# A change to a kernel

A Trainium2 kernel in raw Bass for eight cores. Each change is traced through the code before it is run; then its result is given, and at the end why.

## The inputs

From the reference program:

~~~python
D_MODEL = 2048
BATCH = 8
SEQ = 2048
DEPTH = 1
MIX_WIDTH = D_MODEL
POOL_WIDTH = D_MODEL // 2
POOL_WINDOWS = (2, 4, 8, 16)
POOL_GROUP = POOL_WIDTH // len(POOL_WINDOWS)
RET_WIDTH = MIX_WIDTH - POOL_WIDTH
RET_HEADS = 4
RET_HEAD_DIM = RET_WIDTH // RET_HEADS
RET_CHUNK = 128
ROPE_BASE = 10000.0
D_FF = -(-8 * D_MODEL // (3 * 256)) * 256
IN_WIDTH = POOL_WIDTH + 4 * RET_WIDTH
N_MOD = 6
EPS = 1e-6
kernel_name = 'hybrid_pool_retention_encoder_block'
def setup_inputs(seed: int = 0) -> dict:
    key = jax.random.key(seed)
    ks = jax.random.split(key, 20)
    f32 = jnp.float32
    L = DEPTH
    def nrm(k, shape, fan_in):
        return jax.random.normal(k, shape, f32) * (fan_in ** -0.5)
    base = np.log(-np.log(1.0 - 2.0 ** (-5.0 - np.arange(RET_HEADS)))).astype(np.float32)
    return {
        'x': jax.random.normal(ks[0], (BATCH, SEQ, D_MODEL), f32),
        'c': jax.random.normal(ks[1], (BATCH, D_MODEL), f32),
        'w_ada': nrm(ks[2], (L, D_MODEL, N_MOD * D_MODEL), D_MODEL),
        'b_ada': 0.02 * jax.random.normal(ks[3], (L, N_MOD * D_MODEL), f32),
        'norm1_g': 1.0 + 0.02 * jax.random.normal(ks[4], (L, D_MODEL), f32),
        'w_in': nrm(ks[5], (L, D_MODEL, IN_WIDTH), D_MODEL),
        'pool_w': nrm(ks[6], (L, len(POOL_WINDOWS), POOL_GROUP, POOL_GROUP), POOL_GROUP),
        'pool_scale': 1.0 + 0.02 * jax.random.normal(ks[7], (L, POOL_WIDTH), f32),
        'ret_decay_fwd': jnp.asarray(base)[None, :] + 0.05 * jax.random.normal(ks[8], (L, RET_HEADS), f32),
        'ret_decay_bwd': jnp.asarray(base)[None, :] + 0.05 * jax.random.normal(ks[9], (L, RET_HEADS), f32),
        'w_out': nrm(ks[10], (L, MIX_WIDTH, D_MODEL), MIX_WIDTH),
        'norm2_g': 1.0 + 0.02 * jax.random.normal(ks[11], (L, D_MODEL), f32),
        'w_gate': nrm(ks[12], (L, D_MODEL, D_FF), D_MODEL),
        'w_up': nrm(ks[13], (L, D_MODEL, D_FF), D_MODEL),
        'w_down': nrm(ks[14], (L, D_FF, D_MODEL), D_FF),
        'final_g': 1.0 + 0.02 * jax.random.normal(ks[15], (D_MODEL,), f32),
    }
~~~

## The kernel

This version passes the check below. Parts that the changes do not touch are left out, as marked.

~~~python
import numpy as np
import concourse.bass as bass
import concourse.mybir as mybir
from concourse.bass_utils import run_bass_kernel_spmd
F32 = mybir.dt.float32
BF16 = mybir.dt.bfloat16
U8 = mybir.dt.uint8
ALU = mybir.AluOpType
AF = mybir.ActivationFunctionType
AX = mybir.AxisListType
S = 2048
D = 2048
KC = 16
DFF = 5632
NFC = 44
NCH = 16
NH = 4
# ... lines 18 to 23 left out
class Tally:
# ... lines 25 to 34 left out
    def done(self, name, *event, by=1):
        h = self.sem(name)
        self.count[name] = self.count.get(name, 0) + by
        if event:
            if self.final:
                assert self.value[event] == (name, self.count[name]), event
            else:
                assert event not in self.value, event
                self.value[event] = (name, self.count[name])
        return h, by
    def landed(self, name, *event):
        return self.done(name, *event, by=16)
    def at(self, *event):
        if not self.final:
            return None, 1
        name, v = self.value[event]
        return self.handle[name], v
# ... lines 52 to 55 left out
    def wait_ge(self, sem, v):
        if self.top.get(id(sem), 0) < v:
            self.top[id(sem)] = v
            self.e.wait_ge(sem, v)
class Count:
    def wait_ge(self, *a, **k):
        return self
    then_inc = matmul = transpose = activation = tensor_copy = tensor_tensor = tensor_scalar = wait_ge
    scalar_tensor_tensor = reciprocal = reduce_sum = memset = dma_start = wait_ge
class Arena:
# ... lines 66 to 74 left out
    def at(self, off, shape, dtype, parts=128):
        esz = 2 if dtype == BF16 else 4
        ne = int(np.prod(shape))
        assert off + ne * esz <= self.n
        ap = self.t[0:parts, off:off + ne * esz].bitcast(dtype)
        if len(shape) == 2:
            ap = ap.rearrange("p (a b) -> p a b", b=shape[1])
        elif len(shape) == 3:
            ap = ap.rearrange("p (a b c) -> p a b c", b=shape[1], c=shape[2])
        return ap
    def alloc(self, shape, dtype, parts=128):
        esz = 2 if dtype == BF16 else 4
        return self.at(self.take(int(np.prod(shape)) * esz), shape, dtype, parts)
def v256(ap):
    return ap.rearrange("p (a b) -> p a b", b=256)
def v512(ap):
    return ap.rearrange("p (a b) -> p a b", b=512)
# ... lines 92 to 99 stand in the diff
    def __init__(self):
        self.steps = []
        self.freed = {b: None for b in range(8)}
        self.ngrp = 0
        self.grp_of = {}
# ... lines 105 to 108 left out
        self.slab_end = {}
        self.tile_end = {}
        self.late = []
        self.kdt_used = {}
        self.cast_of = {}
# ... lines 114 to 120 stand in the diff
        self.stat_used = {}
# ... lines 122 to 128 left out
    def add(self, *step):
        self.steps.append(step)
    def bank(self, b, *emptied_by):
        prior, self.freed[b] = self.freed[b], emptied_by
        return prior
# ... lines 134 to 138 left out
    def grp(self, key, tile):
        g = self.ngrp
        self.ngrp += 1
        self.slab_end[key] = ("grp", g)
        self.tile_end[tile] = ("grp", g)
        return g, g % 3, self.bank(g % 3, "ev", g)
    def mod_slab(self, v, cb, bank):
        self.add("mod", v, cb, bank, self.bank(bank, "modT", v) if cb == 0 else None)
    def ada_load(self):
# ... lines 148 to 171 stand in the diff
        self.add("xload", m)
    def norm(self, m):
        self.add("nrm", m, *self.stat("xn", m))
    def xtr(self, m):
        if m < NCH:
            self.add("xtr", m, self.bank(4, "hT", m, 0), self.bank(5, "hT", m, 1))
    def norm_ahead(self, m):
        if m < NCH:
            self.norm(m)
            if m + 4 < NCH:
                self.xload(m + 4)
    def prefetch(self, upto):
        while self.nwin < min(upto, len(WIN_ORDER)):
            self.add("winload", self.nwin)
            self.nwin += 1
# ... lines 187 to 194 left out
    def pool_lin(self, gi):
        for tt in range(4):
            k = self.nstg
            self.nstg += 1
            bk = [4 + (2 * (k + 1) + dc) % 4 for dc in range(2)]
# ... lines 200 to 207 left out
    def opening(self):
        self.add("init")
        for cb in range(8):
# ... lines 211 to 223 left out
        self.nmod = 0
        self.prefetch(2)
        self.add("pwload", 3)
        self.add("pwload", 2)
# ... lines 228 to 267 stand in the diff
        order = [(1, fc, tt) for fc in range(2) for tt in range(4)] + [(0, fc, tt) for tt in range(4) for fc in range(2)]
# ... lines 269 to 276 stand in the diff
                next(sa_, None)
            next(tabs, None)
            next(tabs, None)
            if i == 10:
                for _ in tabs:
                    pass
                self.cs_load()
# ... lines 284 to 299 stand in the diff
        self.ncs += 1
    def rope(self, c, h):
        for tt in range(4):
# ... lines 303 to 305 left out
            self.add("ropeA", c, h, tt, i, *self.grp((c, h), tt))
            yield
            self.add("ropeB", c, h, tt, i, *self.grp((c, h), tt))
# ... lines 309 to 317 left out
        for tt in range(4):
# ... lines 319 to 367 left out
    def alternate(self, ga, gb, lead=0, on_first=None):
        for _ in range(lead):
# ... lines 370 to 372 left out
        while live:
            for g in list(live):
                for _ in range(2):
# ... lines 376 to 382 left out
                    yield
    def produce(self, gen, cons, rate):
        acc = 0.0
        while True:
            self.flush()
            try:
                next(gen)
# ... lines 390 to 396 stand in the diff
                acc -= 1.0
                next(cons, None)
    def heads(self):
        def stream_b():
            for gi in (1, 0):
                yield from self.pool_win(gi, 0)
                yield from self.pool_win(gi, 1)
                for _ in range(2):
                    yield
# ... lines 406 to 410 left out
        self.rounds = 0
# ... lines 412 to 414 left out
        for h in range(NH):
            self.prefetch(pos + 3)
# ... lines 417 to 422 left out
            self.prefetch(pos + 5)
            self.ocons = self.outs(h)
# ... lines 425 to 431 stand in the diff
        self.live = True
        def out_round():
            if not self.live:
                return
            self.flush()
            if next(self.ocons, "end") == "end":
                self.live = False
        for i in WO_ORDER:
            self.add("woload", i)
        self.add("ctload", 0)
        self.add("x1load", 0)
        self.add("ctload", 1)
        self.add("x1load", 1)
        self.add("bcast", 2, [(0, self.bank(0, "bc", 2, 0)), (1, self.bank(1, "bc", 2, 1)),
                              (0, self.bank(0, "bc", 2, 2)), (1, self.bank(1, "bc", 2, 3))])
        out_round()
        while self.qdone < 0:
# ... lines 449 to 492 left out
    def gateup(self):
# ... lines 494 to 496 left out
        def lanes():
# ... lines 498 to 505 left out
        for q_, (jp, tt) in enumerate(GU_SEQ):
# ... lines 507 to 518 left out
            sl = []
# ... lines 520 to 542 left out
        for tt in range(4):
# ... lines 544 to 568 left out
def build_nc():
    nc = bass.Bass("TRN2", target_bir_lowering=False)
    def din(name, shape, dt=F32):
        return nc.dram_tensor(name, shape, dt, kind="ExternalInput").ap()
    x = din("x", [S, D])
    cT = din("cT", [128, KC])
    crow = din("crow", [D])
    w_ada = din("w_ada", [48, 128, 4096])
    b_ada = din("b_ada", [128, 6 * KC])
# ... lines 578 to 593 left out
    catT = nc.dram_tensor("catT", [8, 128, KC - 2, 256], BF16).ap()
# ... lines 595 to 598 left out
    ar = Arena(nc, 207 * 1024)
    PS = [nc.alloc_psum_tensor(f"ps{i}", [128, 512], F32) for i in range(8)]
# ... lines 601 to 610 left out
    cact = ar.alloc((KC,), BF16)
    bT = ar.alloc((6, KC), F32)
    modT = ar.alloc((6, KC), F32)
# ... lines 614 to 622 left out
    o_W = [ar.take(8192) for _ in range(3)]
    o_X = ar.take(16384)
    o_hT = ar.take(65536)
    o_KV0 = ar.take(16384)
    o_CS = ar.take(8192)
# ... lines 628 to 636 left out
    LB = (L * 4 + 63) // 64 * 64
    o_up = [o_MISC + i * LB for i in range(4)]
# ... lines 639 to 642 left out
    slab_at = {"W0": o_W[0], "W1": o_W[1], "W2": o_W[2], "A0": o_X, "A1": o_X + 8192, "KVa": o_KV0, "KVb": o_KV0 + 8192}
    slab = {n_: ar.at(o_, (4096,), BF16) for n_, o_ in slab_at.items()}
    SC1 = [ar.at(o_, (4096,), BF16) for o_ in o_up + [o_sa, o_sb, o_po, o_W[2]]]
    c_bc = ar.at(o_X + 12288, (D,), BF16)
    junk = c_bc
# ... lines 648 to 660 stand in the diff
    cm = ar.at(o_CS, (514,), F32)
# ... lines 662 to 672 left out
    retn = [ar.at(o_MISC + 10752 + i * 512, (DH,), BF16) for i in range(2)]
    rstg = [ar.at(o_MISC + 11776 + i * 1024, (2, 256), BF16) for i in range(3)]
    assert o_MISC + 11776 + 3072 <= o_KV1
    b1 = modT[:, 0, :]
    wo = [ar.at(o_, (4096,), BF16) for o_ in (o_W[0], o_W[2], o_W[1], o_KV0 + 8192, o_CS, o_hT, o_hT + 8192, o_hT + 16384)]
    o_x1 = o_hT + 3 * 8192
    x1 = [ar.at(o_x1 + i * 8192, (D,), F32) for i in range(3)]
    g1_bc = ar.at(o_hT + 6 * 8192, (D,), F32)
    ct = [ar.at(o_, (KC - 2, 256), BF16) for o_ in (o_KV0, o_hT + 7 * 8192)]
    tmpA = [ar.at(o_RT + i * 2048, (512,), F32) for i in range(2)]
    h2m = ar.at(o_X + 8192, (KC, 128), BF16)
    b2 = modT[:, 3, :]
# ... lines 685 to 687 left out
    h2T = [ar.at(o_, (4, KC, 128), BF16) for o_ in o_T]
    pre = [ar.at(o_KV0, (4096,), BF16), ar.at(o_x1 + 8192, (4096,), BF16)]
# ... lines 690 to 699 left out
    plan = Plan()
    T = Tally(nc)
    done, landed, at = T.done, T.landed, T.at
# ... lines 703 to 705 left out
    def nslab(jg):
# ... lines 707 to 709 left out
    def tensor(e):
        w = Waits(e)
        def group(key, g, b, fr, fc, tt):
# ... lines 713 to 715 left out
            sl = v256(slab[WIN_SLOT[WIN_ORDER.index(key)]])
# ... lines 717 to 719 left out
            ins.then_inc(*done("pe", "grp", g))
# ... lines 721 to 723 left out
        for kind, *a in plan.steps:
            if kind == "mod":
                v, cb, b, fr = a
                w.wait_ge(*at("cact1"))
# ... lines 728 to 737 stand in the diff
                m, *frs = a
                w.wait_ge(*at("ident"))
                w.wait_ge(*at("xn", m))
# ... lines 741 to 752 left out
            elif kind == "plin":
                gi, tt, k, bk, frs = a
# ... lines 755 to 771 left out
            elif kind == "vgrp":
# ... lines 773 to 777 left out
                sl = v256(slab[WIN_SLOT[WIN_ORDER.index(("v", h))]])
# ... lines 779 to 784 left out
            elif kind == "ktr":
# ... lines 786 to 789 left out
                for n in ns_:
                    for fc in range(2):
                        c0 = (n % 2) * 256 + fc * 128
                        ins = e.transpose(out=PSB[7][:, c0:c0 + 128], in_=kT[h % 2][:, fc, n * 128:(n + 1) * 128], identity=ident)
                ins.then_inc(*done("pe", "ktr", h, dirn, ns_[-1]))
            elif kind == "kdelta":
# ... lines 796 to 800 left out
                c0 = (n % 2) * 256
# ... lines 802 to 815 left out
            elif kind == "outmm":
# ... lines 817 to 831 left out
                ins.then_inc(*done("pe", "omm", h, n))
            elif kind == "outtr":
# ... lines 834 to 838 left out
                    ins = e.transpose(out=PSB[3][:, ec * 128:(ec + 1) * 128], in_=retn[n % 2][:, ec * 128:(ec + 1) * 128], identity=ident)
# ... lines 840 to 846 stand in the diff
                        kc = q_ * 4 + i
                        ins = e.matmul(PS[b][:, i * 128:(i + 1) * 128], lhsT=modT[:, v, kc:kc + 1].to_broadcast([128, 128]), rhs=tmpf[:, :],
                                       start=True, stop=True)
                    ins.then_inc(*done("pe", "bcmm", v, q_))
            elif kind == "wout":
                m, db, k, b, fr = a
                mo = (m % 2) * 128
                w.wait_ge(*at("wo", db * 2))
                w.wait_ge(*at("wo", db * 2 + 1))
                w.wait_ge(*at("ct", m // 2))
                w.wait_ge(*at("ot", NH - 1, m))
# ... lines 858 to 870 left out
            elif kind == "gu":
                q_, jp, tt, ld, sl = a
# ... lines 873 to 891 left out
            elif kind == "dn":
# ... lines 893 to 898 left out
                sl, ch = v512(wo[k % 5]), v512(chunk[tt % 2][jg])
# ... lines 900 to 904 left out
            elif kind == "dnlast":
                m, bo, fr = a
                w.wait_ge(*at(*fr))
                for jg in range(NDS):
                    w.wait_ge(*at("last", jg))
                    w.wait_ge(*at("ch", 3, jg))
                    sl, ch = v512(chunk[0][jg]), v512(chunk[1][jg])
# ... lines 912 to 915 left out
    def scalar(e):
        w = Waits(e)
        for kind, *a in plan.steps:
# ... lines 919 to 921 left out
            elif kind == "nrm":
# ... lines 923 to 929 left out
                e.activation(out=st(s_, 1), in_=st(s_, 0), func=AF.Sqrt, scale=1.0 / D, bias=epsb).then_inc(*done("act", "xsd", m))
# ... lines 931 to 936 left out
            elif kind == "pgrp":
                gi, fc, tt, g, b, _ = a
                w.wait_ge(*at("grp", g))
                if gi < 2:
                    w.wait_ge(*at("pooled", gi + 2, fc))
                u = (3 - gi) % 2 * 2 + fc
                e.activation(out=upad[u][:, 8 + tt * 512:8 + (tt + 1) * 512], in_=PS[b][:, :], func=AF.Copy).then_inc(*done("act", "ev", g))
# ... lines 944 to 955 stand in the diff
                e.activation(out=lg, in_=dec_sb, func=AF.Exp).then_inc(*done("act", "lg0"))
                w.wait_ge(*at("lg"))
                e.activation(out=cdec, in_=lg, func=AF.Exp, scale=128.0).then_inc(*done("act", "cdec"))
            elif kind == "tab":
# ... lines 960 to 965 left out
                    o, i_ = rowfb[:, h, item - 1, :], tm[:, 0:128]
# ... lines 967 to 980 stand in the diff
                h, n2, g, b, _ = a
# ... lines 982 to 989 stand in the diff
                h, tt, fc, g, b, _ = a
                w.wait_ge(*at("grp", g))
                if h == 0:
                    w.wait_ge(*at("pooled", 0, 1))
                else:
                    w.wait_ge(*at("ot", h - 1, NCH - 1))
                e.activation(out=sgT[:, fc, tt * 512:(tt + 1) * 512], in_=PS[b][:, :], func=AF.Silu).then_inc(*done("act", "ev", g))
            elif kind == "ktr":
# ... lines 998 to 1004 stand in the diff
                c0 = 256 * (ns_[0] % 2) if len(ns_) == 1 else 0
                c1 = c0 + 256 * len(ns_)
                e.activation(out=kdt2[(ns_[0] // 2) % 2][:, c0:c1], in_=PSB[7][:, c0:c1], func=AF.Copy,
                             scale=kd[:, col:col + 1]).then_inc(*done("act", "kdt", h, dirn, ns_[-1]))
            elif kind == "kcast":
                h, n, dirn, i = a
                w.wait_ge(*at("S", i))
                if dirn == "f":
                    if n >= 2:
                        w.wait_ge(*at("omm", h, n - 1))
                    elif h > 0:
                        w.wait_ge(*at("omm", h - 1, NCH - 1))
# ... lines 1017 to 1022 left out
            elif kind == "outmm":
# ... lines 1024 to 1031 left out
                e.activation(out=retn[n % 2], in_=PS[5][:, 0:256], func=AF.Square, accum_out=st(s_, 0)).then_inc(*done("act", "oss", h, n))
                w.wait_ge(*at("oss", h, n))
                e.activation(out=st(s_, 1), in_=st(s_, 0), func=AF.Sqrt, scale=1.0 / DH, bias=epsb).then_inc(*done("act", "osd", h, n))
            elif kind == "outnorm":
                h, n, s_ = a
                w.wait_ge(*at("ors", h, n))
                e.activation(out=retn[n % 2], in_=PS[5][:, 0:256], func=AF.Copy, scale=st(s_, 2)).then_inc(*done("act", "retn", h, n))
            elif kind == "bcast":
                v, banks = a
                w.wait_ge(*at(*g_last))
                for q_, (b, _) in enumerate(banks):
                    w.wait_ge(*at("bcmm", v, q_))
                    e.activation(out=g1_bc[:, q_ * 512:(q_ + 1) * 512], in_=PS[b][:, :], func=AF.Copy).then_inc(*done("act", "bc", v, q_))
            elif kind == "n2":
                m, s_, prior = a
# ... lines 1047 to 1053 stand in the diff
            elif kind == "n2tr":
# ... lines 1055 to 1060 stand in the diff
                    elif m > 0:
                        w.wait_ge(*at("h2st", m - 1))
# ... lines 1063 to 1069 left out
            elif kind == "cact4":
                w.wait_ge(*at("cin4"))
                e.activation(out=c_bc, in_=c_in4, func=AF.Silu).then_inc(*done("act", "cbc4"))
            elif kind == "gu":
                q_, jp, tt, ld, sl = a
# ... lines 1075 to 1093 left out
    def vector(e):
        w = Waits(e)
        def lane_half(fl, i, half):
            sl = slice(half * 1024, half * 1024 + 1024)
            return e.scalar_tensor_tensor(out=fl[:, sl], in0=fl[:, sl], scalar=1.0, in1=c_bc[:, sl], op0=ALU.mult, op1=ALU.mult,
                                          accum_out=macc[:, i % 2, half:half + 1])
        def lane_sum(v, col, i):
            return e.scalar_tensor_tensor(out=modT[:, v, col:col + 1], in0=macc[:, i % 2, 0:1], scalar=macc[:, i % 2, 1:2],
                                          in1=bT[:, v, col:col + 1], op0=ALU.add, op1=ALU.add)
        def pool_part(gi, fc, part):
# ... lines 1104 to 1120 left out
            if part == (0, 1, 1, 2)[gi]:
# ... lines 1122 to 1128 left out
                for sd, c0 in ((0, 8), (1, S)):
                    ev = etmp[:, sd * 8:sd * 8 + 8]
                    e.tensor_tensor(out=ev, in0=cu[:, c0:c0 + 8], in1=edge_sb[:, gi, sd, :], op=ALU.mult).then_inc(*done("dve", "edged", gi, fc, sd))
                    w.wait_ge(*at("edged", gi, fc, sd))
                    e.tensor_tensor(out=po[:, c0 - 8:c0], in0=ev, in1=up[:, c0:c0 + 8],
                                    op=ALU.subtract).then_inc(*(done("dve", "pooled", gi, fc) if sd else done("dve")))
        for kind, *a in plan.steps:
# ... lines 1136 to 1139 left out
            elif kind == "mod":
                v, cb, b, _ = a
# ... lines 1142 to 1148 stand in the diff
                e.reciprocal(out=st(s_, 2), in_=st(s_, 1)).then_inc(*done("dve", "xrs", m))
# ... lines 1150 to 1152 left out
                e.tensor_scalar(out=xh[m % 3], in0=xt[m % 4], scalar1=st(s_, 2), scalar2=None, op0=ALU.mult).then_inc(*done("dve", "xn", m))
# ... lines 1154 to 1159 left out
            elif kind == "a1":
                w.wait_ge(*at("modT", 1))
                w.wait_ge(*at("g1n"))
                e.scalar_tensor_tensor(out=a1, in0=modT[:, 1, :], scalar=1.0, in1=g1n_sb, op0=ALU.add, op1=ALU.mult).then_inc(*done("dve", "a1"))
# ... lines 1164 to 1182 left out
            elif kind == "tab":
# ... lines 1184 to 1198 left out
                else:
                    col = cm[:, 512:513] if item == 3 else cm[:, 513:514]
                    ins = e.tensor_tensor(out=tm[:, 0:1], in0=col, in1=lf if item == 3 else lb, op=ALU.mult)
                ins.then_inc(*done("dve", "tabin", h, item))
# ... lines 1203 to 1225 stand in the diff
                w.wait_ge(*at("cs", i))
                if i == 0:
                    w.wait_ge(*at("tab", NH - 1, 4))
                else:
                    w.wait_ge(*at("roped", *plan.rope_of[i - 1]))
                e.tensor_tensor(out=rt[0], in0=PS[b][:, :], in1=csb[i % 2][:, 0, :], op=ALU.mult).then_inc(*done("dve"))
                e.tensor_tensor(out=rt[1], in0=PS[b][:, :], in1=csb[i % 2][:, 1, :], op=ALU.mult).then_inc(*done("dve", "ev", g))
            elif kind == "ropeB":
                c, h, tt, i, g, b, _ = a
                sl = slice(tt * 512, (tt + 1) * 512)
                dst = kT[h % 2] if c == "k" else qT
# ... lines 1237 to 1246 stand in the diff
                w.wait_ge(*at("rope2", i))
                e.tensor_tensor(out=dst[:, 0, sl], in0=rt[0], in1=rt[2], op=ALU.subtract).then_inc(*done("dve", "rope3", i))
                w.wait_ge(*at("rope3", i))
                e.tensor_tensor(out=rt[2], in0=PS[b][:, :], in1=csb[i % 2][:, 0, :], op=ALU.mult).then_inc(*done("dve", "ev", g))
                w.wait_ge(*at("ev", g))
                e.tensor_tensor(out=dst[:, 1, sl], in0=rt[1], in1=rt[2], op=ALU.add).then_inc(*done("dve", "roped", c, h, tt))
            elif kind == "kdelta":
                h, n, dirn, first, b, i, _, _ = a
                w.wait_ge(*at("kdmm", h, dirn, n))
                if i >= 2:
                    w.wait_ge(*at("cast", *plan.s32_of[i - 2]))
                if first:
                    e.tensor_copy(out=S32[i % 2], in_=PS[b][:, :]).then_inc(*done("dve", "S", i))
                else:
                    col = h if dirn == "f" else 4 + h
# ... lines 1262 to 1280 left out
            elif kind == "outtr":
# ... lines 1282 to 1284 left out
                w.wait_ge(*at("ev", plan.g_grp[h, n // 4]))
# ... lines 1286 to 1295 left out
                    dst = rstg[r4][:, :, (n % 2) * 128:(n % 2) * 128 + 128]
# ... lines 1297 to 1303 stand in the diff
                m, db, k, b, _ = a
# ... lines 1305 to 1310 left out
                e.tensor_tensor(out=tmpA[k % 2], in0=PS[b][:, :], in1=g1_bc[:, ds_], op=ALU.mult).then_inc(*done("dve", "wo", m, db))
                w.wait_ge(*at("wo", m, db))
# ... lines 1313 to 1340 left out
            elif kind == "gu":
                q_, jp, tt, ld, sl = a
# ... lines 1343 to 1378 left out
            elif kind == "finm":
# ... lines 1380 to 1382 left out
                e.reduce_sum(out=st(s_, 0), in_=ssq[:, m * 4:m * 4 + 4], axis=AX.X).then_inc(*done("dve", "fsum", tt, m))
# ... lines 1384 to 1388 left out
    def gpsimd(e):
        w = Waits(e)
        for kind, *a in plan.steps:
            if kind == "sc1load":
                cb, = a
                e.dma_start(out=SC1[cb], in_=w_ada[8 + cb]).then_inc(*landed(f"dt{cb}" if cb < 7 else "dW2", "ada", 1, cb))
# ... lines 1395 to 1420 stand in the diff
                same = [j for j in range(i) if WIN_SLOT[j] == n_]
                if same:
                    w.wait_ge(*at(*plan.slab_end[WIN_ORDER[same[-1]]]))
                elif n_ == "A0":
                    w.wait_ge(*at("xT", NCH - 1, 1))
                c, h = WIN_ORDER[i]
                e.dma_start(out=slab[n_], in_=w_in[(WIN_BASE[c] + h * 256) // 256]).then_inc(*landed("d" + n_, "win", c, h))
            elif kind == "pwload":
                gi, = a
                if gi < 2:
                    w.wait_ge(*at("plmm", gi + 2, 3, 1))
                e.dma_start(out=pw[gi % 2], in_=pool_w[gi].rearrange("(cc p) d -> p cc d", p=128)).then_inc(*landed(f"dpw{gi % 2}", "pw", gi))
            elif kind == "woload":
                i, = a
# ... lines 1435 to 1441 stand in the diff
                    w.wait_ge(*at("roped", "q", NH - 1, 3))
                else:
                    w.wait_ge(*at(*g_last))
                e.dma_start(out=wo[i], in_=w_out[i]).then_inc(*landed(f"dwo{i}", "wo", i))
            elif kind == "preload":
# ... lines 1447 to 1452 left out
                e.dma_start(out=pre[i], in_=(w_gate, w_up)[i][0]).then_inc(*landed(f"dpre{i}", "pre", i))
            elif kind == "ringload":
                k, what, key = a
                if k >= 5:
                    w.wait_ge(*at(*plan.ring_end[k - 5]))
# ... lines 1458 to 1483 left out
    def sync(e):
        w = Waits(e)
        for kind, *a in plan.steps:
# ... lines 1487 to 1492 left out
            elif kind == "xload":
                m, = a
                if m == 4:
                    w.wait_ge(*at("ada", 1, 7))
                if m >= 4:
                    w.wait_ge(*at("xn", m - 4))
                e.dma_start(out=xt[m % 4], in_=x[m * 128:(m + 1) * 128, :]).then_inc(*landed(f"dxt{m % 4}", "x", m))
            elif kind == "smallload":
                e.dma_start(out=edge_sb.rearrange("p a b c -> p (a b c)"), in_=edge).then_inc(*landed("dedge", "edge"))
                e.dma_start(out=dec_sb, in_=decay).then_inc(*landed("ddec", "dec"))
                e.dma_start(out=g2n_sb, in_=g2n).then_inc(*landed("dg2n", "g2n"))
                e.dma_start(out=psc_sb, in_=pscale).then_inc(*landed("dpsc", "psc"))
                w.wait_ge(*at("xn", 14))
                e.dma_start(out=cm, in_=cmat).then_inc(*landed("dcm", "cm"))
# ... lines 1507 to 1518 stand in the diff
                    w.wait_ge(*at("tabin", NH - 1, 4))
                else:
                    w.wait_ge(*at("roped", *plan.rope_of[i - 2]))
                e.dma_start(out=csb[i % 2].rearrange("p a b -> p (a b)"), in_=cs[i % 4]).then_inc(*landed(f"dcs{i % 2}", "cs", i))
            elif kind == "outtr":
                h, n, _ = a
                if h < NH - 1 and n % 2 == 1:
                    r4 = (n // 2) % 3
                    w.wait_ge(*at("ot", h, n))
                    e.dma_start(out=catT[n // 2][:, 8 + 2 * h:10 + 2 * h, :], in_=rstg[r4]).then_inc(*landed(f"drstg{r4}", "rst", h, n // 2))
# ... lines 1529 to 1648 left out
    for gi, w in enumerate((2, 4, 8, 16)):
# ... lines 1650 to 1654 left out
    return cs, cm, edge.reshape(128, 64), np.eye(128, dtype=np.float32)
_NC_CACHE = {}
def kernel(x, c, w_ada, b_ada, norm1_g, w_in, pool_w, pool_scale, ret_decay_fwd, ret_decay_bwd,
           w_out, norm2_g, w_gate, w_up, w_down, final_g):
    f = lambda a: np.ascontiguousarray(np.asarray(a, dtype=np.float32))
    x, c = f(x), f(c)
    cs, cm, edge, identf = _consts()
    pp = lambda v: np.ascontiguousarray(v.reshape(-1, 128).T)
    tiles = lambda w, n: np.ascontiguousarray(w.reshape(KC, 128, -1, n).transpose(2, 1, 0, 3)).reshape(-1, 128, KC * n)
# ... lines 1664 to 1672 stand in the diff
            np.concatenate([f(ret_decay_fwd)[0], f(ret_decay_bwd)[0]])[None, :], (128, 8))),
        "w_out": np.ascontiguousarray(wo).reshape(8, 128, 4096),
        "w_gate": tiles(f(w_gate)[0], 256), "w_up": tiles(f(w_up)[0], 256),
        "w_down": np.ascontiguousarray(wd).reshape(4, 128, NFC * 512),
# ... lines 1677 to 1690 left out
~~~

## The check

Each version is built for the chip and then run in the instruction-level simulator with its race detector on. The run must end, and the outputs must be finite and agree with the reference within bounds. A version can fail by a data race, a semaphore race, a deadlock, NaN or inf, wrong values, a read of memory that it has not written, or a refusal by the build. The simulator fills memory that was never written with NaN and refuses most reads of bytes that still belong to an earlier tile. The race detector takes semaphore waits and drains, with what follows from them, as order. Queue order serves between TensorE's matmuls and transposes, except in the row-tile case below; on another engine it does not order a compute instruction's write after an earlier compute instruction's read, whatever the distance. It also counts as data races, when nothing orders them, two engines on one PSUM bank and 32-partition quadrant, reads included; two matmuls from different row tiles of one tiling mode into one bank and quadrant; and two Pool instructions in which different Q7 cores both read or both write the same 16 partitions, the cores being counted from each operand's start partition. A wait on an engine's compute instruction covers its earlier compute instructions. Most reads of SBUF or PSUM bytes last written under another tensor's name are refused, padding included.

## Change 1, to the kernel above

~~~diff
--- before.py
+++ after.py
@@ -92,8 +92,9 @@
 WIN_ORDER = [("p", 3), ("p", 2), ("p", 1), ("p", 0)] + [(c, h) for h in range(NH) for c in ("k", "v", "q", "g")]
 WIN_BASE = {"p": 0, "q": 1024, "k": 2048, "v": 3072, "g": 4096}
 WIN_SLOT = ["W0", "W1", "A0", "W1", "A0", "W0", "W1", "A0", "W0", "W1", "A0", "W0", "W1", "A0", "W0", "W1", "A0", "W0", "W1", "A0"]
-SHIFT_SLOT = ["W2", "A1", "KVa", "KVb", "W2", "A1", "KVa", "W2"]
-LANES = [(v, col) for v in (3, 4, 2) for col in range(KC)]
+SHIFT_SLOT = ["W2", "KVa", "KVb", "A1", "W2", "KVa", "KVb", "A1"]
+MODS = [(v, cb) for v in (3, 4, 2) for cb in range(8)]
+MOD_SLOT = ["W2", "A1"]
 WO_ORDER = (0, 1, 3, 2, 4, 5, 6, 7)
 GU_SEQ = [(0, 0), (0, 2), (0, 3), (1, 0), (1, 2), (1, 3), (0, 1), (1, 1)] + [(jp, tt) for jp in range(2, NJP) for tt in range(4)]
 class Plan:
@@ -114,7 +115,7 @@
         self.ns32 = 0
         self.nrope = 0
         self.ncs = 0
-        self.nlane = 0
+        self.nslab = 0
         self.nada = 0
         self.nwin = 0
         self.nstg = 0
@@ -148,24 +149,21 @@
         if self.nada < 8:
             self.add("adaload", self.nada)
             self.nada += 1
-    def lane_load(self):
-        if self.nlane < len(LANES):
-            self.add("laneload", self.nlane)
-            self.nlane += 1
+    def slab_load(self):
+        if self.nslab < len(MODS):
+            self.add("modload", self.nslab)
+            self.nslab += 1
     def mod_jobs(self):
         for cb in range(8):
             self.mod_slab(0, cb, 3)
-            if cb != 3:
-                self.ada_load()
+            self.ada_load()
             yield
-        for i in range(len(LANES)):
-            self.add("laneA", i)
-            yield
-            self.add("laneB", i)
-            self.lane_load()
+        for v, cb in MODS:
+            self.add("mod", v, cb, 3, None)
+            self.slab_load()
             yield
     def mod_step(self):
-        if self.nmod < 8 + 2 * len(LANES):
+        if self.nmod < 8 + len(MODS):
             next(self.jobs)
             self.nmod += 1
     def xload(self, m):
@@ -228,40 +226,42 @@
         for m in range(4, 8):
             self.xload(m)
         groups = [(gi, fc, t) for t in range(4) for gi, fc in ((3, 0), (3, 1), (2, 0), (2, 1))]
-        after = {0: (4,), 1: (5,), 2: (6, 7)}
-        after.update({m - 5: (m,) for m in range(8, NCH)})
+        after = {1: (4,), 2: (5, 6), 3: (7,), 4: (8,), 5: (9,), 6: (10, 11), 8: (12,), 9: (13,), 10: (14, 15)}
         self.add("scale", 0)
         self.norm_ahead(4)
         for i, (gi, fc, t) in enumerate(groups):
-            if i == 10:
-                self.add("smallload")
-            if i < 3:
-                self.norm_ahead(5 + i)
             self.pool_group(gi, fc, t)
+            if i == 0:
+                self.norm_ahead(5)
             for m in after.get(i, ()):
-                if m >= 7:
-                    self.norm_ahead(m + 1)
+                if m != 6:
+                    self.norm_ahead(m + 2 if m < 6 else m + 1)
                 self.xtr(m)
                 if m % 4 == 3:
                     self.add("scale", m // 4)
+            if i == 4:
+                self.ada_load()
             if i == 10:
-                for _ in range(4):
+                self.add("smallload")
+                self.prefetch(3)
+                for _ in range(3):
                     self.ada_load()
-                self.prefetch(3)
+            if i in (11, 12, 14, 15):
+                self.mod_step()
             if i == 12:
+                self.prefetch(4)
                 for _ in self.pool_win(3, 0):
                     pass
     def pools(self):
         tabs = self.tables()
-        self.prefetch(4)
-        for _ in range(4):
-            self.mod_step()
         def stream_a():
             yield from self.pool_win(3, 1)
             yield from self.pool_lin(3)
             self.add("pwload", 1)
             yield from self.pool_win(2, 0)
             yield from self.pool_win(2, 1)
+            for _ in range(4):
+                yield
             yield from self.pool_lin(2)
             self.add("pwload", 0)
         sa_ = stream_a()
@@ -269,8 +269,6 @@
         for i, (gi, fc, tt) in enumerate(order):
             if i % 2 == 1 and self.nmod < 8:
                 self.mod_step()
-            if i == 3:
-                self.add("cload")
             self.pool_group(gi, fc, tt)
             next(sa_, None)
             if tt % 2 == 0:
@@ -284,16 +282,15 @@
                 self.cs_load()
             if i == 7:
                 self.prefetch(6)
+            if i in (11, 13, 15):
+                self.add("shift", (i - 11) // 2)
         for _ in sa_:
             pass
         while self.nmod < 8:
             self.mod_step()
-        self.pool_tile_end = dict(self.tile_end)
-        for tt in range(4):
-            self.add("shift", tt)
-        self.add("cact")
-        for _ in range(3):
-            self.lane_load()
+        self.add("shift", 3)
+        for _ in range(2):
+            self.slab_load()
     def cs_load(self):
         if self.ncs < 8 * NH:
             self.add("csload", self.ncs)
@@ -390,7 +387,7 @@
             except StopIteration:
                 return
             self.rounds += 1
-            if (self.nmod - 8) * 108 < (self.rounds - 17) * 96:
+            if (self.nmod - 8) * 106 < (self.rounds - 17) * 24:
                 self.mod_step()
             acc += rate
             while acc >= 1.0:
@@ -425,7 +422,7 @@
             self.produce(self.alternate(self.rope("q", h), self.gates(h), 4, lambda p_=pos: self.prefetch(p_ + 6)),
                          both(self.bchain(h), self.ocons), 0.8125)
             pos += 4
-        while self.nmod < 8 + 2 * len(LANES):
+        while self.nmod < 8 + len(MODS):
             self.mod_step()
         self.add("a2")
     def outproj(self):
@@ -648,13 +645,13 @@
     xh = [ar.at(o_X + i * 4096, (D,), BF16) for i in range(3)]
     hT = [ar.at(o_hT + t * 16384, (KC, 512), BF16) for t in range(4)]
     xt = [ar.at(o_, (D,), F32) for o_ in (o_KV0, o_KV0 + 8192, o_CS, o_RT)]
-    c_in = ar.at(o_KV0 + 8192, (D,), F32)
     upad = [ar.at(o_, (L,), F32) for o_ in o_up]
     sa, sb = ar.at(o_sa, (L,), F32), ar.at(o_sb, (L,), F32)
     pooledT = ar.at(o_po, (2, S), BF16)
     stg = [ar.at(o_stg + i * 2048, (2, 2, 256), BF16) for i in range(2)]
+    stg_up = {1: [ar.at(o_up[0] + i * 2048, (2, 2, 256), BF16) for i in range(4)],
+              0: [ar.at(o_up[2] + i * 2048, (2, 2, 256), BF16) for i in range(4)]}
     pw = [ar.at(o_pw + i * 1024, (2, 256), BF16) for i in range(2)]
-    lane = [ar.at(o_, (2048,), BF16) for o_ in (o_W[2], o_W[2] + 4096, o_X + 8192)]
     kT = [ar.at(o_, (2, S), BF16) for o_ in (o_KV0, o_KV1)]
     vtok = [ar.at(o_ + 8192, (NCH, DH), BF16) for o_ in (o_KV0, o_KV1)]
     csb = [ar.at(o_CS + i * 4096, (2, 512), F32) for i in range(2)]
@@ -728,10 +725,11 @@
                 w.wait_ge(*at("ada", v, cb))
                 if fr:
                     w.wait_ge(*at(*fr))
-                sl = v256(SC1[cb] if v == 1 else slab[SHIFT_SLOT[cb]])
+                sl = v256(SC1[cb] if v == 1 else slab[SHIFT_SLOT[cb] if v == 0 else MOD_SLOT[cb % 2]])
                 for i in range(2):
+                    col = (256 + 16 * v if v > 1 else 0) + 2 * cb + i
                     for kc in range(KC):
-                        ins = e.matmul(PS[b][:, 2 * cb + i:2 * cb + i + 1], lhsT=sl[:, kc, i * 128:(i + 1) * 128], rhs=cact[:, kc:kc + 1],
+                        ins = e.matmul(PS[b][:, col:col + 1], lhsT=sl[:, kc, i * 128:(i + 1) * 128], rhs=cact[:, kc:kc + 1],
                                        start=(kc == 0), stop=(kc == KC - 1))
                 ins.then_inc(*done("pe", "modmm", v, cb))
             elif kind == "xtr":
@@ -840,7 +838,10 @@
                 ins.then_inc(*done("pe", "otr", h, n))
             elif kind == "bcast":
                 v, banks = a
-                w.wait_ge(*at("modT", v, KC - 1))
+                if v == 2:
+                    w.wait_ge(*at("modT", 2))
+                else:
+                    w.wait_ge(*at("modT", 5, KC - 1))
                 for q_, (b, fr) in enumerate(banks):
                     w.wait_ge(*at(*fr))
                     for i in range(4):
@@ -944,12 +945,15 @@
             elif kind == "plin":
                 gi, tt, k, bk, _ = a
                 w.wait_ge(*at("psc"))
-                if k >= 2:
+                if 2 <= k < 8:
                     w.wait_ge(*at("pst", k - 2))
+                elif k >= 8:
+                    w.wait_ge(*at("pooled", gi, 1))
+                so = stg[k % 2] if gi > 1 else stg_up[gi][tt]
                 for dc in range(2):
                     w.wait_ge(*at("plmm", gi, tt, dc))
                     col = gi * 2 + dc
-                    e.activation(out=stg[k % 2][:, :, dc, :], in_=PS[bk[dc]][:, :].rearrange("p (a b) -> p a b", b=256),
+                    e.activation(out=so[:, :, dc, :], in_=PS[bk[dc]][:, :].rearrange("p (a b) -> p a b", b=256),
                                  func=AF.Copy, scale=psc_sb[:, col:col + 1]).then_inc(*done("act", "plev", gi, tt, dc))
             elif kind == "tab0":
                 w.wait_ge(*at("dec"))
@@ -967,14 +971,10 @@
                 else:
                     o, i_ = kd[:, 4 * (item - 3) + h:4 * (item - 3) + h + 1], tm[:, 0:1]
                 e.activation(out=o, in_=i_, func=AF.Exp).then_inc(*done("act", "tab", h, item))
-            elif kind == "cact":
-                w.wait_ge(*at("cin"))
-                w.wait_ge(*at("modmm", 0, 7))
-                e.activation(out=c_bc, in_=c_in, func=AF.Silu).then_inc(*done("act", "cbc"))
             elif kind == "shift":
                 t, = a
                 w.wait_ge(*at("modT", 0))
-                w.wait_ge(*at(*plan.pool_tile_end[t]))
+                w.wait_ge(*at("grp", plan.grp_of["p", 0, 1, t]))
                 for kc in range(2, KC, 3):
                     e.activation(out=hT[t][:, kc, :], in_=hT[t][:, kc, :], func=AF.Identity, bias=b1[:, kc:kc + 1]).then_inc(*done("act", "sh", t, kc))
             elif kind == "vgrp":
@@ -982,8 +982,9 @@
                 w.wait_ge(*at("grp", g))
                 if h >= 2:
                     w.wait_ge(*at("omm", h - 2, NCH - 1))
-                elif h == 0:
-                    w.wait_ge(*at("cbc"))
+                elif h == 1:
+                    for k in range(12, 16):
+                        w.wait_ge(*at("pst", k))
                 e.activation(out=vtok[h % 2][:, n2 * 2:n2 * 2 + 2, :], in_=PS[b][:, :].rearrange("p (a b) -> p a b", b=256),
                              func=AF.Copy).then_inc(*done("act", "ev", g))
             elif kind == "ggrp":
@@ -998,7 +999,8 @@
                 h, ns_, dirn, _, used = a
                 w.wait_ge(*at("ktr", h, dirn, ns_[-1]))
                 w.wait_ge(*at("tab", NH - 1, 4))
-                w.wait_ge(*at("pooled", 1, 1))
+                for k in range(8, 12):
+                    w.wait_ge(*at("pst", k))
                 if used:
                     w.wait_ge(*at(*used))
                 col = h if dirn == "f" else 4 + h
@@ -1047,7 +1049,7 @@
                 w.wait_ge(*at("x1f", m, 3))
                 if prior:
                     w.wait_ge(*at(*prior))
-                w.wait_ge(*at("modT", *LANES[-1]))
+                w.wait_ge(*at("modmm", *MODS[-1]))
                 e.activation(out=junk, in_=x1[m % 3], func=AF.Square, accum_out=st(s_, 0)).then_inc(*done("act", "n2ss", m))
                 w.wait_ge(*at("n2ss", m))
                 e.activation(out=st(s_, 1), in_=st(s_, 0), func=AF.Sqrt, scale=1.0 / D, bias=epsb).then_inc(*done("act", "n2sd", m))
@@ -1055,6 +1057,7 @@
                 m, half, b, direct, _ = a
                 if half == 0:
                     w.wait_ge(*at("a2"))
+                    w.wait_ge(*at("modmm", *MODS[-1]))
                     w.wait_ge(*at("n2tr", m, 0))
                     if direct:
                         w.wait_ge(*at("ot", NH - 1, NCH - 1))
@@ -1142,7 +1145,8 @@
                 if cb == 7:
                     w.wait_ge(*at("modmm", v, 7))
                     w.wait_ge(*at("bias"))
-                    e.tensor_tensor(out=modT[:, v, :], in0=PS[b][:, 0:KC], in1=bT[:, v, :], op=ALU.add).then_inc(*done("dve", "modT", v))
+                    c0 = 256 + 16 * v if v > 1 else 0
+                    e.tensor_tensor(out=modT[:, v, :], in0=PS[b][:, c0:c0 + KC], in1=bT[:, v, :], op=ALU.add).then_inc(*done("dve", "modT", v))
             elif kind == "nrm":
                 m, s_, _ = a
                 w.wait_ge(*at("xsd", m))
@@ -1203,23 +1207,11 @@
             elif kind == "shift":
                 t, = a
                 w.wait_ge(*at("modT", 0))
-                w.wait_ge(*at(*plan.pool_tile_end[t]))
+                w.wait_ge(*at("grp", plan.grp_of["p", 0, 1, t]))
                 for kc in range(KC):
                     if kc % 3 != 2:
                         e.tensor_scalar(out=hT[t][:, kc, :], in0=hT[t][:, kc, :], scalar1=b1[:, kc:kc + 1], scalar2=None,
                                         op0=ALU.add).then_inc(*done("dve", "sh", t, kc))
-            elif kind == "laneA":
-                i, = a
-                w.wait_ge(*at("cbc"))
-                w.wait_ge(*at("lane", i))
-                if i >= 2:
-                    w.wait_ge(*at("modT", *LANES[i - 2]))
-                lane_half(lane[i % 3], i, 0).then_inc(*done("dve", "lane0", i))
-            elif kind == "laneB":
-                i, = a
-                lane_half(lane[i % 3], i, 1).then_inc(*done("dve", "lane1", i))
-                w.wait_ge(*at("lane1", i))
-                lane_sum(*LANES[i], i).then_inc(*done("dve", "modT", *LANES[i]))
             elif kind == "ropeA":
                 c, h, tt, i, g, b, _ = a
                 w.wait_ge(*at("grp", g))
@@ -1237,10 +1229,13 @@
                 w.wait_ge(*at("grp", g))
                 if c == "k" and h >= 2:
                     w.wait_ge(*at("smm", h - 2, NCH - 1))
+                elif c == "k" and h == 1:
+                    for k in range(12, 16):
+                        w.wait_ge(*at("pst", k))
                 elif c == "q" and h == 0:
                     w.wait_ge(*at("plmm", 0, 3, 1))
-                    w.wait_ge(*at("pst", 15))
-                    w.wait_ge(*at("pst", 14))
+                    w.wait_ge(*at("pst", 7))
+                    w.wait_ge(*at("pst", 6))
                 elif c == "q":
                     w.wait_ge(*at("smm", h - 1, NCH - 1))
                 e.tensor_tensor(out=rt[2], in0=PS[b][:, :], in1=csb[i % 2][:, 1, :], op=ALU.mult).then_inc(*done("dve", "rope2", i))
@@ -1297,7 +1292,7 @@
                 e.tensor_tensor(out=dst, in0=PSB[3][:, 0:256].rearrange("p (a b) -> p a b", b=128), in1=sgT[:, :, ns],
                                 op=ALU.mult).then_inc(*done("dve", "ot", h, n))
             elif kind == "a2":
-                w.wait_ge(*at("modT", 4, KC - 1))
+                w.wait_ge(*at("modT", 4))
                 w.wait_ge(*at("g2n"))
                 e.scalar_tensor_tensor(out=a2, in0=modT[:, 4, :], scalar=1.0, in1=g2n_sb, op0=ALU.add, op1=ALU.mult).then_inc(*done("dve", "a2"))
             elif kind == "wout":
@@ -1395,26 +1390,24 @@
             elif kind == "adaload":
                 cb, = a
                 n_ = SHIFT_SLOT[cb]
-                if cb in (0, 4, 7):
-                    w.wait_ge(*at("modmm", 1, 7) if cb == 0 else at("modmm", 0, 0 if cb == 4 else 4))
-                elif cb == 1:
+                if cb >= 4:
+                    w.wait_ge(*at("modmm", 0, cb - 4))
+                elif n_ == "W2":
+                    w.wait_ge(*at("modmm", 1, 7))
+                elif n_ == "A1":
                     w.wait_ge(*at("xT", 14, 1))
                     w.wait_ge(*at("xsd", 15))
-                elif cb == 5:
-                    w.wait_ge(*at("modmm", 0, 1))
-                elif cb == 6:
-                    w.wait_ge(*at("modmm", 0, 2))
-                else:
-                    w.wait_ge(*at("xn", 12 if cb == 2 else 13))
+                else:
+                    w.wait_ge(*at("xn", 12 if n_ == "KVa" else 13))
                 e.dma_start(out=slab[n_], in_=w_ada[cb]).then_inc(*landed("d" + n_, "ada", 0, cb))
-            elif kind == "laneload":
+            elif kind == "modload":
                 i, = a
-                v, col = LANES[i]
-                if i >= 3:
-                    w.wait_ge(*at("lane1", i - 3))
+                v, cb = MODS[i]
+                if i >= 2:
+                    w.wait_ge(*at("modmm", *MODS[i - 2]))
                 else:
                     w.wait_ge(*at("modmm", 0, 7))
-                e.dma_start(out=lane[i % 3], in_=w_ada[v * 8 + col // 2][:, (col % 2) * 2048:(col % 2) * 2048 + 2048]).then_inc(*landed(f"dln{i % 3}", "lane", i))
+                e.dma_start(out=slab[MOD_SLOT[i % 2]], in_=w_ada[v * 8 + cb]).then_inc(*landed("d" + MOD_SLOT[i % 2], "ada", v, cb))
             elif kind == "winload":
                 i, = a
                 n_ = WIN_SLOT[i]
@@ -1435,7 +1428,7 @@
                 if i in (0, 2):
                     w.wait_ge(*at(*plan.slab_end["v" if i == 0 else "q", NH - 1]))
                 elif i == 1:
-                    w.wait_ge(*at("modT", *LANES[-1]))
+                    w.wait_ge(*at("modmm", *MODS[-2]))
                 elif i == 3:
                     w.wait_ge(*at("omm", 2, NCH - 1))
                 elif i == 4:
@@ -1507,12 +1500,11 @@
             elif kind == "plin":
                 gi, tt, k, _, _ = a
                 w.wait_ge(*at("plev", gi, tt, 1))
+                so = stg[k % 2] if gi > 1 else stg_up[gi][tt]
+                ss = k % 2 if gi > 1 else 2 + k - 8
                 for th in range(2):
-                    ins = e.dma_start(out=catT[2 * tt + th][:, gi * 2:gi * 2 + 2, :], in_=stg[k % 2][:, th])
-                    ins.then_inc(*(landed(f"dstg{k % 2}", "pst", k) if th else landed(f"dstg{k % 2}")))
-            elif kind == "cload":
-                w.wait_ge(*at("modmm", 0, 3))
-                e.dma_start(out=c_in, in_=crow.partition_broadcast(128)).then_inc(*landed("dcin", "cin"))
+                    ins = e.dma_start(out=catT[2 * tt + th][:, gi * 2:gi * 2 + 2, :], in_=so[:, th])
+                    ins.then_inc(*(landed(f"dstg{ss}", "pst", k) if th else landed(f"dstg{ss}")))
             elif kind == "csload":
                 i, = a
                 if i < 2:
@@ -1664,9 +1656,9 @@
     wo = f(w_out)[0].reshape(2, 8, 128, 4, 512).transpose(3, 0, 2, 1, 4)
     wd = f(w_down)[0].reshape(NFC, 128, 4, 512).transpose(2, 1, 0, 3)
     wa = f(w_ada)[0]
-    lanes = wa[:, 4096:].reshape(D, 32, 2, 128).transpose(1, 3, 2, 0).reshape(32, 128, 4096)
+    lanes = wa[:, 10240:].reshape(D, 8, 2, 128).transpose(1, 3, 2, 0).reshape(8, 128, 4096)
     shared = {
-        "w_ada": np.concatenate([tiles(np.ascontiguousarray(wa[:, :4096]), 256), lanes], axis=0), "b_ada": pp(f(b_ada)[0]),
+        "w_ada": np.concatenate([tiles(np.ascontiguousarray(wa[:, :10240]), 256), lanes], axis=0), "b_ada": pp(f(b_ada)[0]),
         "g1n": pp(f(norm1_g)[0]), "g2n": pp(f(norm2_g)[0]), "fg": f(final_g),
         "w_in": tiles(f(w_in)[0], 256), "pool_w": f(pool_w)[0], "pscale": pp(f(pool_scale)[0]),
         "decay": np.ascontiguousarray(np.broadcast_to(
~~~

### Trace

**Step 1. Hunks in order.**
- `SHIFT_SLOT` reordered; `MODS` (24 slabs, v = 3, 4, 2) and `MOD_SLOT` W2/A1 replace `LANES`.
- `mod_jobs` emits `("mod", v, cb, 3, None)`: TensorE, PSUM bank 3, no bank-free event.
- The opening and pools are reordered: norms, transposes, ada loads, small loads, and shifts.
- Pacing becomes 106/24 in `produce`.
- `c_in` and `lane` go; `stg_up` arrives in upad[0] and upad[2].
- The mod matmul gets columns 304–319, 320–335 and 288–303 for v = 3, 4, 2.
- `plin`, `vgrp`, `ktr`, `n2`, `n2tr`, `ropeB`, `bcast`, `a2` and `woload` change waits.
- `adaload` waits are rewritten; `modload` replaces `laneload`; `cload` and `cact` are removed.
- The host tiles 10240 columns of `wa`, leaving 8 lane tiles.

**Step 2. Host layout.** 10240/256 = 40 tiles, and 2048/256 = 8 lanes, so `w_ada` stays at 48. `v * 8 + cb` for v = 2..4 gives 16..39, all in normal tile form. The indices agree.

**Step 3. Ada loads.** The slots for cb 0..7 are W2, KVa, KVb, A1, W2, KVa, KVb, A1.
- cb 0 waits `modmm 1,7`, the last reader of `SC1[7]` in W2.
- cb 1 and 2 wait `xn` 12 and 13, the last readers of xt[0] and xt[1].
- cb 3 waits `xT 14,1` (xh[2]) and `xsd 15` (junk).
- cb 4..7 wait `modmm 0, cb-4`, the same slot's previous reader.

`ada_load` runs once at i = 4, three times at i = 10, and after each mod step. Thus cb 3 is issued before the mod of cb 3 at i = 15, and `xtr` 14 and 15 are planned at i = 10. No cycle appears here.

**Step 4. Opening order.** Norm 5 follows group 0; i = 1 gives norm 6 and xtr 4; i = 2 gives norm 7, xtr 5 and xtr 6; i = 3 gives norm 8 and xtr 7. Norm 7 needs xh[1], freed by xtr 4, already planned. Scale 1 is planned at i = 3 before group 4, scale 2 at i = 6 before group 8, and scale 3 at i = 10 before group 12. Each norm precedes its transpose.

**Step 5. Shifts.** Can shift 0 at i = 11 precede the last pool reader of hT[0]? The second half of `order` ends each tt with fc = 1, so index 9 is `(0,1,0)`. Four mod steps precede `pools`, and four more at i = 1, 3, 5, 7 complete modT 0. Shift 3 follows index 15. `grp("p",0,1,t)` therefore covers the reads. The filling of `grp_of` is left out.

**Step 6. Pool staging.** gi = 1 uses upad[0] and upad[1]; gi = 0 uses upad[2] and upad[3]. k = 8..11 writes four 2048-byte tiles in upad[0], after `pooled 1,1`; k = 12..15 writes upad[2] after `pooled 0,1`. Each tile has its own semaphore, `dstg2` to `dstg9`, with two 16-increments and a wait on the full 32. For reuse, `ktr` waits pst 8..11, while `vgrp` and k-`ropeB` at h = 1 wait pst 12..15. For qT, pst 6 and 7 replace 14 and 15, since stg[0] and stg[1] now end there. Other overlays of that area are left out.

**Step 7. Removed `cbc` wait.** vtok[0] lies over KVb, now read by `mod 0,2` and `mod 0,6`. `vgrp` waits a later TensorE group, and a wait on a compute instruction covers earlier compute instructions on that engine. That closes it.

**Step 8. Mod slabs.** Load i = 0 and 1 wait `modmm 0,7`; later ones wait `modmm` of i-2, the same slot. Index 22 is W2, so wo[1] correctly waits `MODS[-2]`; index 23 is A1, and `n2` (junk) and `n2tr` (h2m) wait `MODS[-1]`. The memory reuse in SBUF is covered.

**Step 9. Bank 3 in the heads: column contents.** The output transposes write `PSB[3][:, ec * 128:(ec + 1) * 128]`, bf16 0..255, which is fp32 columns 0..127. The mods write 288..335. Each mod column runs its sixteen matmuls back to back, so a `start=True` elsewhere in the bank cannot clear bits midway, and finished data stays. The values would be preserved.

**Step 10. Bank 3: engines.** Does anything keep TensorE out of bank 3 while VectorE reads it? VectorE's `outtr` step does `e.tensor_tensor(out=dst, in0=PSB[3][:, 0:256]..., in1=sgT[:, :, ns], ...)` and signals `("ot", h, n)`. The Trainium skill's PSUM page states that two engines on one bank and quadrant collide even at disjoint columns. Both operands span 128 partitions.

The new mod step waits only `cact1` and `ada v,cb`; `if fr:` is skipped because `None` is passed. `ada` comes from a Pool DMA that waited `modmm` of two slabs earlier, which says nothing of a recent `ot`. So the order must come from some other TensorE wait planned between the `outtr` and the mod.

**Step 11. Trips.** In `produce`, a round is flush, `next(gen)`, then perhaps a mod, then `next(cons)`. With nmod-8 = 0 the test first holds at rounds = 18; for 1 it needs (r-17)·24 > 106, r = 22; for 2, r = 26; for 23, r-17 > 101.6, r = 119. Four heads with 16 groups in each half give about 128 rounds, so many mods likely fall while `outs` supplies transposes, 64 in all and perhaps more than one per two rounds.

If a consumer step emits `outtr(h,n)` in round r-1 and a mod falls in round r, TensorE has one projection group between them. `grp` makes that group wait on the `ev` of its bank's previous user, three groups back. That eviction precedes `ot(h,n)` in VectorE's order, or belongs to ScalarE in gate and v groups. It does not cover the read. Another `ot`-dependent wait, such as the next transpose's, would come after the mod. The exact interleaving and the `outs` body are left out, but no printed line reserves the bank at the mod.

**Step 12. Second opening on the same bank.** At cb = 7 VectorE reads `PS[b][:, c0:c0 + KC]` from bank 3. `mod_slab` recorded `modT` through `bank` for cb = 0, but the new loop bypasses it, so neither the next `outtr` nor mod (4,0) is told to await `modT 3`. Mod (4,0) comes four to five rounds later, where a rope eviction could cover it transitively. An `outtr` planned in the very next consumer step waits the previous `ot`, older than `modT 3`, and ScalarE's `retn`. That may leave it exposed too.

**Step 13. Consumers of the results.** `modT 3` precedes `modT 4`, so `a2` covers b2; `bcast` v = 2 waits `modT 2`. These hold, and no NaN or wrong column index appears.

**Step 14. Weighing.** Slots, layouts, shifts and staging close on printed waits. The weak place is bank 3: 24 new matmul slabs with `None` as bank release, spread among transposes whose VectorE reads use the same bank and quadrants. Separate columns keep the mods from overwriting the transposes' data, but do not protect against a bank conflict. The forecast is a data race on PSUM bank 3 between the mod matmuls and the `ot` read, with the `modT` read behind it; the remaining doubt is an unseen wait in `outs` that might order every instance.

Verdict before the run: it fails with a data race (chance of passing: 27 in 100).

### Result

The version failed with a data race.

~~~text
PsumBankConflict: PSUM bank conflict (core 0): DVE READ(ps3) and the earlier PE WRITE(ps3) both use PSUM bank 3, partitions 0-31, and nothing orders them: the earlier instruction is PE instruction #2314 and engine DVE is only synchronized with PE instructions through #2275.
Prior Instruction I-2542 :  PE Matmult out=[dt.float32@ps3_set+312:[[512, 128], [1, 1]]] in=[dt.bfloat16@arena_set+614:[[105984, 128], [1, 1]], dt.bfloat16@arena_set+11232:[[105984, 128], [1, 128]]] start_tensor_calc=False stop_tensor_calc=False tile_size=(128, 128) tile_position=(0, 0) 
Current Instruction I-19545 : DVE TensorTensor out=[dt.bfloat16@arena_set+79712:[[105984, 128], [256, 2], [1, 128]]] in=[dt.bfloat16@ps3_set:[[1024, 128], [1, 256]], dt.bfloat16@arena_set+89184:[[105984, 128], [2048, 2], [1, 128]]] op=AluOpType.mult  update:S[dve]++1
~~~

## Trying a fix

Steps 10 to 12 found it. PE #2314 is mod (3, 4), i = 0: 256 + 48 + 8 = column 312. DVE's `ot` product reads ps3, knowing PE only through #2275. Each slab needs the latest planned `ot`; PE must also await the `modT` read after cb = 7.

~~~diff
--- before.py
+++ after.py
@@ -160,5 +160,6 @@
             yield
         for v, cb in MODS:
-            self.add("mod", v, cb, 3, None)
+            prior = next((s for s in reversed(self.steps) if s[0] == "outtr"), None)
+            self.add("mod", v, cb, 3, ("ot", prior[1], prior[2]) if prior else ("modT", 0))
             self.slab_load()
             yield
@@ -733,4 +734,6 @@
                                        start=(kc == 0), stop=(kc == KC - 1))
                 ins.then_inc(*done("pe", "modmm", v, cb))
+                if v > 1 and cb == 7:
+                    w.wait_ge(*at("modT", v))
             elif kind == "xtr":
                 m, *frs = a
~~~

Every new slab now starts after VectorE's read of the latest planned transpose, or after `modT 0`. TensorE cannot write bank 3 again until a finished vector has been read. The waits name steps already planned, so a cycle is unlikely, though an unseen gate dependency of `outtr` could make one. Semaphore values and PSUM columns stay as they were. Another fault in the unprinted SBUF overlays may still have been hidden, which keeps some doubt. Chance of passing: 77 in 100.

The patched version passed the check.

The run confirms that the two waits order bank 3; the patched version was not run on a chip. The patch cures the fault and keeps all 24 slabs on TensorE. Its wait for `modT` stands right after the last slab of each vector, so it holds all later TensorE work, not only the next use of bank 3. No run tested that wait alone.

## Why change 1 failed

The deciding rule, in the check and on the Trainium skill's PSUM page, is that two engines may not access one bank and quadrant with nothing to order them, even at disjoint columns. Before the change `laneA` and `laneB` on VectorE computed these vectors, so TensorE did not write them to bank 3. By that page, overlapping accesses on a chip raise `PSUM_COLLISION`, and colliding reads mostly return wrong data; this kernel on a chip is not run.

The trace in hindsight. The forecast was right. Step 10 decided it, and step 11 argued that `grp` waits need not cover the read.

Recounted: thresholds 18, 22, 26 and 119 hold, and slab (3, 4), index 4, comes due at round 35.

Step 11 rested on left-out lines: `outs`, part of `alternate`, and the placing of 64 transposes, which is the total for four heads; `outproj` still steps `self.ocons`. Its "more than one per two rounds" cannot be checked from the printed lines, and the forecast does not need that rate. The message settles its doubt for one pair.

Steps 5, 6 and 12 also leaned on unseen lines. Step 12's second exposure, the `modT` read, is not in the message; the patched version closes it with a TensorE wait after cb = 7, so whether it was a race on its own stays untested.

To carry over. When work moves to TensorE into a PSUM bank whose earlier contents another engine reads, check that every slab, not just the first, is ordered after that reader, by a wait of its own or by one that it follows, and that the bank's next user is ordered after the reader of the new work. Disjoint columns are no protection.
